# A change to a kernel

A Trainium2 kernel in Tile. Each change is traced through the code before it is run; then its result is given, and at the end why.

## The inputs

From the reference program:

~~~python
D_MODEL = 1024
BATCH = 1
SEQ = 256
DEPTH = 2
EPS = 1e-6
A_HEADS = 8
A_DHEAD = 64
A_QK = A_HEADS * 2 * A_DHEAD
A_V = A_HEADS * 2 * A_DHEAD
Q_BLOCK = 128
M_HEADS = 8
M_DQK = 64
M_DV = 128
M_QK = M_HEADS * M_DQK
M_V = M_HEADS * M_DV
CONV_K = 4
CHUNK = 64
F_BIAS_OFFSET = 3.0
D_FF = 2816
FFN_SCALE = 0.5
SPLIT_SIZES = [A_QK, A_QK, A_V, M_QK, M_QK, M_V, M_V, M_HEADS, M_HEADS, 2 * D_MODEL]
SPLIT_IDX = [int(v) for v in np.cumsum(SPLIT_SIZES)[:-1]]
C_IN = int(sum(SPLIT_SIZES))
kernel_name = "hybrid_diffattn_mlstm_macaron"
_drawn_inputs = setup_inputs
def setup_inputs(seed: int = 0) -> dict:
    key = jax.random.key(seed)
    ks = iter(jax.random.split(key, 32))
    L = DEPTH
    def nrm(shape, scale):
        return scale * jax.random.normal(next(ks), shape, jnp.float32)
    def gain(shape):
        return 1.0 + nrm(shape, 0.05)
    return {
        "x": nrm((BATCH, SEQ, D_MODEL), 1.0),
        "ffn1_norm_pre": gain((L, D_MODEL)),
        "ffn1_w_gu": nrm((L, D_MODEL, 2 * D_FF), D_MODEL ** -0.5),
        "ffn1_w_down": nrm((L, D_FF, D_MODEL), D_FF ** -0.5),
        "ffn1_norm_post": gain((L, D_MODEL)),
        "mix_norm_pre": gain((L, D_MODEL)),
        "w_in": nrm((L, D_MODEL, C_IN), D_MODEL ** -0.5),
        "attn_lam_q1": nrm((L, A_DHEAD), 0.1),
        "attn_lam_k1": nrm((L, A_DHEAD), 0.1),
        "attn_lam_q2": nrm((L, A_DHEAD), 0.1),
        "attn_lam_k2": nrm((L, A_DHEAD), 0.1),
        "attn_norm_w": gain((L, 2 * A_DHEAD)),
        "conv_w": nrm((L, CONV_K, 2 * M_QK), CONV_K ** -0.5),
        "conv_b": nrm((L, 2 * M_QK), 0.02),
        "igate_b": nrm((L, M_HEADS), 0.1),
        "fgate_b": F_BIAS_OFFSET + nrm((L, M_HEADS), 0.5),
        "mlstm_norm_w": gain((L, M_HEADS, M_DV)),
        "w_proj_a": nrm((L, A_V, D_MODEL), A_V ** -0.5),
        "w_proj_m": nrm((L, M_V, D_MODEL), M_V ** -0.5),
        "gate_b": nrm((L, 2 * D_MODEL), 0.01),
        "w_out": nrm((L, D_MODEL, D_MODEL), D_MODEL ** -0.5),
        "mix_norm_post": gain((L, D_MODEL)),
        "ffn2_norm_pre": gain((L, D_MODEL)),
        "ffn2_w_gu": nrm((L, D_MODEL, 2 * D_FF), D_MODEL ** -0.5),
        "ffn2_w_down": nrm((L, D_FF, D_MODEL), D_FF ** -0.5),
        "ffn2_norm_post": gain((L, D_MODEL)),
    }
def setup_inputs(seed=0):
    import zlib
    import numpy as np
    out = dict(_drawn_inputs(seed))
    spreads = {}
    factors = {'attn_lam_q2': 3.45, 'conv_b': 3.218, 'igate_b': 64.0, 'gate_b': 8.0}
    for name, (base, spread) in spreads.items():
        noise = np.random.default_rng([zlib.crc32(name.encode()), seed]).standard_normal(out[name].shape)
        drawn = base * np.exp(spread * noise) if base else spread * noise
        out[name] = __import__('jax').numpy.asarray(drawn.astype(out[name].dtype))
    for name, factor in factors.items():
        out[name] = (out[name] * factor).astype(out[name].dtype)
    return out
~~~

## The kernel

This version passes the check below. Parts that the changes do not touch are left out, as marked.

~~~python
import heapq
import math
from contextlib import ExitStack
import concourse.bass as bass
import concourse.tile as tile
from concourse import mybir
from concourse.masks import make_identity
from concourse._compat import with_exitstack
F32 = mybir.dt.float32
F32R = mybir.dt.float32r
BF16 = mybir.dt.bfloat16
AF = mybir.ActivationFunctionType
ALU = mybir.AluOpType
AX = mybir.AxisListType
P = 128
D = 1024
KD = D // P
T = 2
FF = 2816
FC = 256
NCH = FF // FC
# ... lines 22 to 28 stand in the diff
TR_NS = 107
ATT_STEP0 = 7000
ATT_STEP1 = 5000
REC_STEP = 3500
# ... lines 33 to 74 stand in the diff
    def _push(self, wait, gen, task):
        heapq.heappush(self.heap, (self.now + wait, self.count, gen, task))
        self.count += 1
    def step(self):
        ready, _, gen, task = heapq.heappop(self.heap)
        self.now = max(self.now, ready)
        try:
            cost, wait = next(gen)
        except StopIteration:
            task[0] = True
            return
        self.now += cost
        self._push(wait, gen, task)
    def ran(self, n):
# ... lines 89 to 94 stand in the diff
@with_exitstack
def kernel_body(ctx: ExitStack, tc: tile.TileContext, I, out):
# ... lines 97 to 104 stand in the diff
    raw_pool = ctx.enter_context(tc.tile_pool(name="raw", bufs=RAW_BUFS))
    hi_pool = ctx.enter_context(tc.tile_pool(name="whi", bufs=W_BUFS))
    lo_pool = ctx.enter_context(tc.tile_pool(name="wlo", bufs=W_BUFS))
    w4 = ctx.enter_context(tc.tile_pool(name="w4", bufs=5))
    wb = ctx.enter_context(tc.tile_pool(name="wb", bufs=2))
    w2 = ctx.enter_context(tc.tile_pool(name="w2", bufs=4))
    w1 = ctx.enter_context(tc.tile_pool(name="w1", bufs=6))
    sm = ctx.enter_context(tc.tile_pool(name="sm", bufs=3))
    acc = ctx.enter_context(tc.tile_pool(name="acc", bufs=4, space=bass.MemoryType.PSUM))
    mm = ctx.enter_context(tc.tile_pool(name="mm", bufs=2, space=bass.MemoryType.PSUM))
    tr = ctx.enter_context(tc.tile_pool(name="tr", bufs=2, space=bass.MemoryType.PSUM))
# ... lines 116 to 121 stand in the diff
        for c in range(NCH):
            for kp in range(KD // 2):
                src = [(guv[:, 2 * kp + j, :, c * FC:(c + 1) * FC], (j,)) for j in range(2)]
                W.add((l, n, "gu", c, kp), src, (2, 2, FC))
            for k in range(2 * c - 2, 2 * c if c < NCH - 1 else 2 * NCH):
                if k >= 0:
                    W.add((l, n, "dn", k), [(dn[k * P:(k + 1) * P, :], ())], (D,))
    C0 = dict(q=0, k=1024, v=2048, mq=3072, mk=3584, mv=4096, mo=5120, gate=6144, gl=6160)
    CHUNKS = [("q", 0), ("k", 0), ("va", 0), ("vg", 0), ("q", 1), ("k", 1), ("v", 1), ("mq", 0), ("mk", 0),
              ("mv", 0), ("mv", 1), ("mo", 0), ("mo", 1)]
    GLC = [("gl", 0), ("gl", 1), ("gl", 2), ("gl", 3)]
    SHAPES = {"va": (4, 256), "vg": (3, 272)}
    def add_chunk(l, c):
        w = I["w_in"][l].rearrange("(k p) c -> p k c", p=P)
        nk, n = SHAPES.get(c[0], (2, 512))
# ... lines 137 to 160 left out
    first_row = const.tile([KD, P], F32, name="first_row")
    for hh in range(2):
# ... lines 163 to 168 left out
    ident = const.tile([P, P], F32, name="ident")
# ... lines 170 to 184 left out
    cols = const.tile([P, L * COLS], F32, name="cols")
    lamn = const.tile([P, L], F32, name="lamn")
    gbias = const.tile([P, L, 2 * H], F32, name="gbias")
    def small_operands():
        rows = sm.tile([L * COLS, P], F32, tag="rows", name="rows", bufs=1)
        lamv = w2.tile([P, L, 4, 64], F32, tag="w2", name="lamv")
# ... lines 191 to 201 left out
        pc = tr.tile([P, 512], F32, tag="tr", name="pcols")
        nc.tensor.transpose(out=pc[:, :L * COLS], in_=rows, identity=ident[:L * COLS, :L * COLS])
        nc.vector.tensor_copy(cols, pc[:, :L * COLS])
        for l in range(L):
# ... lines 206 to 209 left out
            prod = w1.tile([P, 2, 64], F32, tag="w1", name=f"prod{l}")
            lv = lamv[:, l].rearrange("p (a b) d -> p a b d", b=2)
            nc.vector.tensor_tensor(prod, lv[:, :, 0, :], lv[:, :, 1, :], op=ALU.mult)
            nc.vector.reduce_sum(dots, prod, axis=AX.X)
            ex = sm.tile([P, 2], F32, tag="dots", name=f"lamexp{l}", bufs=2)
            nc.gpsimd.tensor_tensor(ex, econst[:, 0:2], dots, op=ALU.pow)
            nc.vector.scalar_tensor_tensor(lamn[:, l:l + 1], ex[:, 1:2], -lam_init, ex[:, 0:1],
                                           op0=ALU.add, op1=ALU.subtract)
        yield 107, 0
    def row(ap, nm):
# ... lines 220 to 234 stand in the diff
    def transposes(src, g, nm):
        pt = tr.tile([P, 4, P], F32, tag="tr", name=f"{nm}p{g}")
        for j in range(4):
            k = 4 * g + j
# ... lines 239 to 248 stand in the diff
            junk = w2.tile([P, 512], BF16, tag="junk", name=f"{nm}_j{hh}", bufs=2)
            nc.scalar.activation(junk, src[:, 512 * hh:512 * hh + 512], AF.Square, scale=scale,
                                 accum_out=ss[:, hh:hh + 1])
        return ss
    def rsqrt(dst, ss, eps, nm):
        v = sm.tile([P, 1], F32, tag="rv", name=f"{nm}_v")
        nc.gpsimd.tensor_scalar(v, ss[:, 0:1], ss[:, 1:2], eps, op0=ALU.add, op1=ALU.add)
        nc.gpsimd.tensor_tensor(dst, v, nhalf[:, 0:1], op=ALU.pow)
    def inverse_rms(t, rt, nm):
        ss = squares(x[:, t, :], 1.0 / 32.0, nm, range(2))
        rsqrt(rt[:, t:t + 1], ss, EPS, nm)
    class Sublayer:
        def __init__(self, i, post, pre):
            self.post_row, self.pre_row = post, pre
            self.nm = f"s{i + 1}"
        def begin(self):
# ... lines 265 to 271 stand in the diff
                self.pre = row(self.pre_row, f"{self.nm}pre")
        def prepare(self, t):
            if self.pre is not None:
                self.xp = w4.tile([P, D], F32, tag="w4", name=f"{self.nm}xp{t}")
                for hh in range(2):
                    s = slice(512 * hh, 512 * hh + 512)
                    nc.vector.tensor_tensor(self.xp[:, s], x[:, t, s], self.pre[:, s], op=ALU.mult)
            self.yw = w4.tile([P, D], F32, tag="w4", name=f"{self.nm}yw{t}")
            self.xw = w4.tile([P, D], F32, tag="w4", name=f"{self.nm}xw{t}") if self.pre is not None else None
# ... lines 281 to 288 left out
        def finish(self, t):
            r = sm.tile([P, 1], F32, tag="rr", name=f"{self.nm}r{t}")
            rsqrt(r, self.ss, 4.0 * EPS, f"{self.nm}y{t}")
            hs = [slice(512 * hh, 512 * hh + 512) for hh in range(2)]
            yw = self.yw
            def update(s):
                nc.vector.scalar_tensor_tensor(x[:, t, s], yw[:, s], r, x[:, t, s], op0=ALU.mult, op1=ALU.add)
            if self.pre is None:
                for s in hs:
# ... lines 298 to 321 stand in the diff
        for hh in halves:
            c = slice(512 * hh, 512 * hh + 512)
            mm3(y[hh], s, (w[0][:, c], w[1][:, c]), first, last)
    def dense_tail(ys, n, ks, operand, weights, prepare, half, finish):
        for t in range(T):
# ... lines 327 to 345 stand in the diff
                    flow.need(sub_in.tasks[t])
                xh, xl = sub_in.xT[t]
# ... lines 348 to 374 stand in the diff
                   lambda t, y, hh: so.half(t, y, hh, 1.0 / 16.0), so.finish)
    def mix(l, sub_in, so):
        cb = l * COLS
        rt = sub_in.rt
        rq = sm.tile([P, T], F32, tag="rq", name=f"rq{l}", bufs=2)
        rh = sm.tile([P, T], F32, tag="rh", name=f"rh{l}", bufs=2)
        def chunk(c, handle):
            nk, n = SHAPES.get(c[0], (2, 512))
# ... lines 383 to 406 stand in the diff
        joins = {}
# ... lines 408 to 423 stand in the diff
        nMl = sm.tile([H, 384], F32R, tag="nMl", name=f"nMl{l}", bufs=1)
        gtok = sm.tile([P, T, H], F32, tag="gtok", name=f"gtok{l}", bufs=1)
        em = sm.tile([P, T, H], F32, tag="em", name=f"em{l}", bufs=1)
        def gates():
            def s16(nm):
                return sm.tile([P, T, H], F32, tag="s16", name=f"{nm}{l}", bufs=8)
            fg = gsb[:, :, H:]
# ... lines 431 to 457 stand in the diff
                nc.vector.tensor_scalar_mul(nMh[:, dst], M[:, src], -1.0)
                nc.vector.scalar_tensor_tensor(nMl[:, dst], M[:, src], -1.0, nMh[:, dst].bitcast(F32),
# ... lines 460 to 476 stand in the diff
                nc.scalar.activation(dst, ps[:, 0:256], AF.Copy, scale=rt[:, t:t + 1])
                if half:
                    nc.vector.scalar_tensor_tensor(gsb[:, t, :], ps[:, 256:272], rt[:, t:t + 1], gbias[:, l, :],
                                                   op0=ALU.mult, op1=ALU.add)
            return handle
        def v1(t, ps):
# ... lines 483 to 494 stand in the diff
            joins[key] = joins.get(key, 0) + 1
            if joins[key] == n:
                tasks[key] = flow.spawn(then, wait)
        def attend(h, o):
            g, hh = divmod(h, 4)
# ... lines 500 to 524 stand in the diff
            nc.vector.scalar_tensor_tensor(ratio, sums[:, :, 0], lamn[:, l:l + 1], rec[:, :, 1],
                                           op0=ALU.mult, op1=ALU.mult)
            a = w1.tile([P, 3, P], F32, tag="w1", name=f"a{nm}")
            nc.vector.scalar_tensor_tensor(a[:, 0, :], p0[:, 1, :], ratio[:, 0:1], p0[:, 0, :],
# ... lines 529 to 559 stand in the diff
                for jp in range(2):
                    pt = tr.tile([P, 2, T * P], F32, tag="tr", name=f"{c[0]}p{l}_{jp}")
                    for j in range(2):
                        for t in range(T):
# ... lines 564 to 569 stand in the diff
                    for j in range(2):
                        i = base + 2 * jp + j
                        w[j] = [cols[:, cb + 8 * n + i:cb + 8 * n + i + 1] for n in range(4)]
                        bias = cols[:, cb + 32 + i:cb + 33 + i]
# ... lines 574 to 593 stand in the diff
            nc.gpsimd.memset(mv[g][:, :, :, P:], 1.0)
            def handle(t, ps):
                nc.scalar.activation(mv[g][:, t, :, 0:P], ps.rearrange("p (h d) -> p h d", h=4), AF.Copy,
                                     scale=rt[:, t:t + 1])
            return handle
        def recur(h):
            g, hh = divmod(h, 4)
            nm = f"{l}_{h}"
            A, S = (acc.tile([P, 512], F32, tag="acc", name=f"{n}{nm}") for n in ("zA", "zS"))
            nc.tensor.matmul(A[:, 0:384], lhsT=sel[0][:, h:h + 1].broadcast_to([H, P]), rhs=nMh, start=True, stop=False)
            nc.tensor.matmul(A[:, 0:384], lhsT=sel[0][:, h:h + 1].broadcast_to([H, P]), rhs=nMl, start=False, stop=True)
            r = slice(64 * (h % 2), 64 * (h % 2) + 64)
# ... lines 606 to 625 stand in the diff
            rc = sm.tile([P, T], F32, tag="rc", name=f"rc{nm}")
            nc.vector.reciprocal(rc, dn)
            if g not in hm:
                hm[g] = bt(f"hm{l}_{g}").rearrange("p (t h v) -> p t h v", t=T, h=4)
# ... lines 630 to 653 stand in the diff
                nc.scalar.activation(mo[g][:, t].rearrange("p h d -> p (h d)"), ps, AF.Tanh, scale=rh[:, t:t + 1])
                if t == 1:
                    join(("ym", g), 2, gated(g), 1000)
            return handle
        def spread(first, heads, start, step):
            for i, h in enumerate(heads):
                flow.spawn(first(h), start + step * i)
# ... lines 661 to 697 left out
        def to_ma(t, y, hh):
            s = slice(512 * hh, 512 * hh + 512)
            nc.scalar.copy(ma[t][:, s], y)
        def ma_tile(t):
            ma[t] = bt(f"ma{l}_{t}")
        dense_tail(*proj("w_proj_a", lambda t, k: tuple(z[:, t, k % 4, :] for z in yaT[k // 4]), [(), ()]),
# ... lines 704 to 719 stand in the diff
            if i < 2:
# ... lines 721 to 726 stand in the diff
        def merge(t, y, hh):
            s = slice(512 * hh, 512 * hh + 512)
            nc.vector.scalar_tensor_tensor(u[t][:, s], gm[t][:, s], 1.0, y, op0=ALU.add, op1=ALU.mult)
            nc.vector.tensor_tensor(u[t][:, s], u[t][:, s], ma[t][:, s], op=ALU.add)
        def merge_done(t):
            mT[t] = new_xT(t, f"mT{l}")
# ... lines 733 to 741 left out
    for i, (l, n) in enumerate(order):
        after = order[i + 1] if i + 1 < len(order) else None
        subs.append(Sublayer(i, I[norms[n][1]][l], I[norms[after[1]][0]][after[0]] if after else None))
    sub = Sublayer(-1, None, I["ffn1_norm_pre"][0])
# ... lines 746 to 766 stand in the diff
        so.begin()
        if n == 1:
            mix(l, sub, so)
        else:
            ffn(l, 1 if n == 0 else 2, sub, so)
        sub = so
# ... lines 773 to 795 left out
~~~

## The check

Each version is built for the chip and then run in the instruction-level simulator with its race detector on. The run must end, and the outputs must be finite and agree with the reference within bounds. A version can fail by a data race, a semaphore race, a deadlock, NaN or inf, wrong values, a read of memory that it has not written, or a refusal by the build. The simulator fills memory that was never written with NaN and refuses most reads of bytes that still belong to an earlier tile. Tile gives a tile its slot at its first write; tiles of one tag take their slots in the order in which the code first writes them, while other ready work may be reordered; a deadlock over slots is found when the kernel is built. The race detector takes semaphore waits and drains, with what follows from them, as order. Queue order serves between TensorE's matmuls and transposes, except in the row-tile case below; on another engine it does not order a compute instruction's write after an earlier compute instruction's read, whatever the distance. It also counts as data races, when nothing orders them, two engines on one PSUM bank and 32-partition quadrant, reads included; two matmuls from different row tiles of one tiling mode into one bank and quadrant; and two Pool instructions in which different Q7 cores both read or both write the same 16 partitions, the cores being counted from each operand's start partition. A wait on an engine's compute instruction covers its earlier compute instructions. Most reads of SBUF or PSUM bytes last written under another tensor's name are refused, padding included.

## Change 1, to the kernel above

~~~diff
--- before.py
+++ after.py
@@ -22,7 +22,7 @@
 H = 8
 EPS = 1e-6
 NEG = -1e30
-AHEAD = 4
+PACE = 1500
 RAW_BUFS = 5
 W_BUFS = 8
 MM_NS = 216
@@ -33,42 +33,60 @@
 COLS = 49
 class WeightStream:
     def __init__(self, nc, raw, hi, lo):
-        self.nc, self.raw, self.hi, self.lo = nc, raw, hi, lo
-        self.specs, self.index, self.done, self.next = [], {}, {}, 0
+        self.nc, self.raw_pool, self.hi, self.lo = nc, raw, hi, lo
+        self.specs, self.index, self.left, self.raws, self.done = [], {}, [], {}, {}
+        self.loaded = self.split = self.retired = 0
+        self.last = 0
     def add(self, key, src, dims):
         self.index[key] = len(self.specs)
         self.specs.append((src, dims))
-    def _emit(self, i):
+        self.left.append(T * math.prod(dims))
+    def _view(self, tile, dims):
+        names = "abc"[: len(dims)]
+        flat = tile[:, :math.prod(dims)]
+        return flat.rearrange(f"p ({' '.join(names)}) -> p {' '.join(names)}", **dict(zip(names, dims)))
+    def load_to(self, n):
+        while self.loaded < min(n, len(self.specs)):
+            i = self.loaded
+            src, dims = self.specs[i]
+            self.raws[i] = self.raw_pool.tile([P, D], F32, tag="raw", name=f"raw{i}")
+            dst = self._view(self.raws[i], dims)
+            for s, part in src:
+                self.nc.sync.dma_start(out=dst[(slice(None),) + part], in_=s)
+            self.loaded += 1
+    def split_to(self, n):
         nc = self.nc
-        src, dims = self.specs[i]
-        n = math.prod(dims)
-        names = "abc"[: len(dims)]
-        pat = f"p ({' '.join(names)}) -> p {' '.join(names)}"
-        sizes = dict(zip(names, dims))
-        raw = self.raw.tile([P, D], F32, tag="raw", name=f"raw{i}")
-        for s, part in src:
-            dst = raw[:, :n].rearrange(pat, **sizes)
-            nc.sync.dma_start(out=dst[(slice(None),) + part], in_=s)
-        hi = self.hi.tile([P, D], F32R, tag="whi", name=f"whi{i}")
-        lo = self.lo.tile([P, D], F32R, tag="wlo", name=f"wlo{i}")
-        step = n // 2 if i < 2 else n
-        for at in range(0, n, step):
-            c = slice(at, at + step)
-            nc.scalar.copy(hi[:, c], raw[:, c])
-            nc.vector.tensor_tensor(lo[:, c], raw[:, c], hi[:, c].bitcast(F32), op=ALU.subtract)
-        self.done[i] = (hi[:, :n].rearrange(pat, **sizes), lo[:, :n].rearrange(pat, **sizes))
-    def load_to(self, n):
-        while self.next < min(n, len(self.specs)):
-            self._emit(self.next)
-            self.next += 1
-    def get(self, key):
+        while self.split < min(n, len(self.specs)):
+            i = self.split
+            dims = self.specs[i][1]
+            m = math.prod(dims)
+            self.load_to(i + 1)
+            raw = self.raws.pop(i)
+            hi = self.hi.tile([P, D], F32R, tag="whi", name=f"whi{i}")
+            lo = self.lo.tile([P, D], F32R, tag="wlo", name=f"wlo{i}")
+            step = m // 2 if i < 2 else m
+            for at in range(0, m, step):
+                c = slice(at, at + step)
+                nc.scalar.copy(hi[:, c], raw[:, c])
+                nc.vector.tensor_tensor(lo[:, c], raw[:, c], hi[:, c].bitcast(F32), op=ALU.subtract)
+            self.done[i] = (self._view(hi, dims), self._view(lo, dims))
+            self.split += 1
+            self.load_to(self.split + RAW_BUFS)
+    def tick(self, now):
+        while self.retired < len(self.left) and self.left[self.retired] <= 0:
+            self.retired += 1
+        if now >= self.last + PACE and self.split < self.retired + W_BUFS:
+            self.split_to(self.split + 1)
+            self.last = now
+    def get(self, key, used):
         i = self.index[key]
-        self.load_to(i + AHEAD + 1)
+        self.split_to(i + 1)
+        self.left[i] -= used
         return self.done[i]
 class Flow:
-    def __init__(self):
-        self.now, self.heap, self.count = 0, [], 0
-    def spawn(self, gen, wait):
+    def __init__(self, weights):
+        self.now, self.heap, self.count, self.weights = 0, [], 0, weights
+    def spawn(self, gen, wait=0):
         task = [False]
         self._push(wait, gen, task)
         return task
@@ -89,6 +107,7 @@
         self.now += MM_NS * n
         while self.heap and self.heap[0][0] <= self.now:
             self.step()
+        self.weights.tick(self.now)
     def need(self, *tasks):
         while not all(t[0] for t in tasks):
             self.step()
@@ -97,8 +116,7 @@
     nc = tc.nc
     x_in = I["x"]
     L = I["w_in"].shape[0]
-    ctx.enter_context(tc.manual_schedule(engines={mybir.EngineType.PE}))
-    flow = Flow()
+    ctx.enter_context(tc.manual_schedule(engines={mybir.EngineType.PE, mybir.EngineType.Activation, mybir.EngineType.DVE}))
     const = ctx.enter_context(tc.tile_pool(name="const", bufs=1))
     big = ctx.enter_context(tc.tile_pool(name="big", bufs=13))
     xtp = ctx.enter_context(tc.tile_pool(name="xtp", bufs=1))
@@ -116,6 +134,7 @@
     def bt(nm, dt=F32, n=D):
         return big.tile([P, n], dt, tag="big", name=nm)
     W = WeightStream(nc, raw_pool, hi_pool, lo_pool)
+    flow = Flow(W)
     def add_ffn(l, n):
         gu, dn = I[f"ffn{n}_w_gu"][l], I[f"ffn{n}_w_down"][l]
         guv = gu.rearrange("(k p) (g f) -> p k g f", p=P, g=2)
@@ -220,15 +239,18 @@
         b = wb.tile([P, D], F32, tag="wb", name=nm)
         nc.sync.dma_start(out=b, in_=ap.partition_broadcast(P))
         return b
-    def split_out(dst_h, dst_l, src):
+    def split_out(dst_h, dst_l, src, ns):
         nc.scalar.copy(dst_h, src)
+        yield 0, 250 + ns
         nc.vector.tensor_tensor(dst_l, src, dst_h.bitcast(F32), op=ALU.subtract)
     def columns_split_out(dst_h, dst_l, src, w, nm):
         s = w2.tile([P, 4, P], F32, tag="w2", name=nm)
         nc.vector.tensor_tensor(s, src, w.unsqueeze(2).broadcast_to([P, 4, P]), op=ALU.mult)
-        split_out(dst_h, dst_l, s)
+        yield 0, 800
+        yield from split_out(dst_h, dst_l, s, 480)
     def scaled_split_out(dst_h, dst_l, src, w):
         nc.scalar.activation(dst_h, src, AF.Copy, scale=w)
+        yield 0, 800
         nc.vector.scalar_tensor_tensor(dst_l, src, w, dst_h.bitcast(F32), op0=ALU.mult, op1=ALU.subtract)
     def new_xT(t, nm):
         return tuple(xtp.tile([P, KD, P], F32R, tag=f"xT{p}{t}", name=f"{nm}{p}{t}") for p in "hl")
@@ -239,10 +261,15 @@
             nc.tensor.transpose(out=pt[:, j, :], in_=src[:, k * P:(k + 1) * P], identity=ident)
         return pt
     def transposed(src, xT, nm):
+        pts = []
         for g in range(2):
-            pt = transposes(src, g, nm)
-            split_out(xT[0][:, 4 * g:4 * g + 4, :], xT[1][:, 4 * g:4 * g + 4, :], pt)
-            yield 4 * TR_NS, 1200
+            pts.append(transposes(src, g, nm))
+            yield 4 * TR_NS, 200
+            nc.scalar.copy(xT[0][:, 4 * g:4 * g + 4, :], pts[g])
+        for g in range(2):
+            yield 0, 400
+            hi = xT[0][:, 4 * g:4 * g + 4, :]
+            nc.vector.tensor_tensor(xT[1][:, 4 * g:4 * g + 4, :], pts[g], hi.bitcast(F32), op=ALU.subtract)
     def squares(src, scale, nm, halves):
         ss = sm.tile([P, 2], F32, tag="ss", name=f"{nm}_ss")
         for hh in halves:
@@ -265,7 +292,7 @@
             self.post = self.pre = None
             if self.pre_row is not None:
                 self.rt = sm.tile([P, T], F32, tag="rt", name=f"{self.nm}rt", bufs=2)
-                self.xT, self.tasks = [None] * T, [None] * T
+                self.xT, self.tasks, self.rests = [None] * T, [None] * T, [[True]] * T
         def load(self):
             self.post = row(self.post_row, f"{self.nm}post")
             if self.pre_row is not None:
@@ -298,24 +325,30 @@
                     update(s)
                     nc.sync.dma_start(out=out[0, t * P:(t + 1) * P, s], in_=x[:, t, s])
                 return
-            for s in hs:
-                nc.vector.scalar_tensor_tensor(self.xw[:, s], self.xw[:, s], r, self.xp[:, s],
-                                               op0=ALU.mult, op1=ALU.add)
-            xw, xT = self.xw, new_xT(t, f"{self.nm}xT")
+            xw, xp, xT = self.xw, self.xp, new_xT(t, f"{self.nm}xT")
             def task():
+                yield 0, 1600
+                for s in hs:
+                    nc.vector.scalar_tensor_tensor(xw[:, s], xw[:, s], r, xp[:, s], op0=ALU.mult, op1=ALU.add)
+                yield 0, 900
                 yield from transposed(xw, xT, f"{self.nm}xT{t}")
+            def rest():
                 for s in hs:
                     update(s)
+                    yield 0, 900
                 inverse_rms(t, self.rt, f"{self.nm}n{t}")
             self.xT[t] = xT
-            self.tasks[t] = flow.spawn(task(), 2700)
+            self.tasks[t] = flow.spawn(task())
+            self.rests[t] = flow.spawn(rest(), 5500)
     def mm3(ps, s, w, first, last):
         sh, sl = s
         wh, wl = w
         nc.tensor.matmul(ps, lhsT=sh, rhs=wh, start=first, stop=False)
+        flow.ran(1)
         nc.tensor.matmul(ps, lhsT=sh, rhs=wl, start=False, stop=False)
+        flow.ran(1)
         nc.tensor.matmul(ps, lhsT=sl, rhs=wh, start=False, stop=last)
-        flow.ran(3)
+        flow.ran(1)
     def new_y(nm):
         return [acc.tile([P, 512], F32, tag="acc", name=f"{nm}_{hh}") for hh in range(2)]
     def dense(y, s, w, first, last, halves=(0, 1)):
@@ -327,19 +360,25 @@
             prepare(t)
             for hh in range(2):
                 for k in ks:
-                    dense(ys[t], operand(t, k), weights(k), k == 0, k == n - 1, (hh,))
+                    dense(ys[t], operand(t, k), weights(k, 512), k == 0, k == n - 1, (hh,))
                 half(t, ys[t][hh], hh)
             finish(t)
     def ffn(l, n, sub_in, so):
         ys = [new_y(f"y{l}{n}_{t}") for t in range(T)]
         hT = {}
         tasks = {}
-        def hidden(c, t, hh):
+        def hidden(c, t, ps, rt):
+            sg = w1.tile([P, FC], F32, tag="w1", name=f"sg{l}{n}_{c}_{t}")
+            nc.scalar.activation(sg, ps[:, 0:FC], AF.Silu, scale=rt)
+            yield 0, 600
+            hh = w1.tile([P, FC], F32, tag="w1", name=f"hh{l}{n}_{c}_{t}")
+            nc.vector.scalar_tensor_tensor(hh, ps[:, FC:], rt, sg, op0=ALU.mult, op1=ALU.mult)
+            yield 0, 900
             pt = tr.tile([P, 2, P], F32, tag="tr", name=f"hp{l}{n}_{c}_{t}")
             for j in range(2):
                 nc.tensor.transpose(out=pt[:, j, :], in_=hh[:, j * P:(j + 1) * P], identity=ident)
-            split_out(hT[c][0][:, t], hT[c][1][:, t], pt)
-            yield 2 * TR_NS, 0
+            yield 2 * TR_NS, 200
+            yield from split_out(hT[c][0][:, t], hT[c][1][:, t], pt, 264)
         def gu(c):
             for t in range(T):
                 if c == 0:
@@ -348,27 +387,25 @@
                 rt = sub_in.rt[:, t:t + 1]
                 ps = mm.tile([P, 512], F32, tag="mm", name=f"gu{l}{n}_{c}_{t}")
                 for k in range(KD):
-                    w = [p[:, k % 2].rearrange("p g f -> p (g f)") for p in W.get((l, n, "gu", c, k // 2))]
+                    w = [p[:, k % 2].rearrange("p g f -> p (g f)") for p in W.get((l, n, "gu", c, k // 2), 2 * FC)]
                     mm3(ps, (xh[:, k, :], xl[:, k, :]), w, k == 0, k == KD - 1)
+                if c == 0:
+                    flow.need(sub_in.rests[t])
                 if t == 0:
                     hT[c] = [big.tile([P, T, 2, P], F32R, tag="big", name=f"hT{p}{l}{n}_{c}") for p in "hl"]
-                sg = w1.tile([P, FC], F32, tag="w1", name=f"sg{l}{n}_{c}_{t}")
-                nc.scalar.activation(sg, ps[:, 0:FC], AF.Silu, scale=rt)
-                hh = w1.tile([P, FC], F32, tag="w1", name=f"hh{l}{n}_{c}_{t}")
-                nc.vector.scalar_tensor_tensor(hh, ps[:, FC:], rt, sg, op0=ALU.mult, op1=ALU.mult)
-                tasks[c, t] = flow.spawn(hidden(c, t, hh), 2500)
+                tasks[c, t] = flow.spawn(hidden(c, t, ps, rt))
         def operand(t, k):
             c, j = divmod(k, 2)
             flow.need(tasks[c, t])
             return hT[c][0][:, t, j, :], hT[c][1][:, t, j, :]
-        def weights(k):
-            return W.get((l, n, "dn", k))
+        def weights(k, used):
+            return W.get((l, n, "dn", k), used)
         for c in range(NCH):
             gu(c)
             if 1 <= c < NCH - 1:
                 for k in (2 * c - 2, 2 * c - 1):
                     for t in range(T):
-                        dense(ys[t], operand(t, k), weights(k), k == 0, False)
+                        dense(ys[t], operand(t, k), weights(k, D), k == 0, False)
             if c == 0:
                 so.load()
         dense_tail(ys, 2 * NCH, range(2 * NCH - 4, 2 * NCH), operand, weights, so.prepare,
@@ -383,24 +420,26 @@
             for t in range(T):
                 if c == CHUNKS[0]:
                     flow.need(sub_in.tasks[t])
-                    nc.vector.tensor_scalar_mul(rq[:, t:t + 1], rt[:, t:t + 1], 0.125)
-                    nc.vector.tensor_scalar_mul(rh[:, t:t + 1], rt[:, t:t + 1], 0.5)
                 xh, xl = sub_in.xT[t]
                 ps = mm.tile([P, 512], F32, tag="mm", name=f"in{l}_{c[0]}{c[1]}_{t}")
                 for k in range(KD):
-                    w = [p[:, k % nk] for p in W.get((l, "in", c, k // nk))]
+                    w = [p[:, k % nk] for p in W.get((l, "in", c, k // nk), n)]
                     mm3(ps[:, :n], (xh[:, k, :], xl[:, k, :]), w, k == 0, k == KD - 1)
+                if c == CHUNKS[0]:
+                    flow.need(sub_in.rests[t])
+                    nc.vector.tensor_scalar_mul(rq[:, t:t + 1], rt[:, t:t + 1], 0.125)
+                    nc.vector.tensor_scalar_mul(rh[:, t:t + 1], rt[:, t:t + 1], 0.5)
                 handle(t, ps)
         def proj(n, sT, tasks):
             ys = [new_y(f"{n}{l}_{t}") for t in range(T)]
             def operand(t, k):
                 flow.need(*tasks[t])
                 return sT(t, k)
-            def weights(k):
-                return W.get((l, n, k))
+            def weights(k, used):
+                return W.get((l, n, k), used)
             for t in range(T):
                 for k in range(KD // 2):
-                    dense(ys[t], operand(t, k), weights(k), k == 0, False)
+                    dense(ys[t], operand(t, k), weights(k, D), k == 0, False)
             return ys, KD, range(KD // 2, KD), operand, weights
         qT, kT, v, qk, mv, hm, mo, sel = ({} for _ in range(8))
         yaT, ymT = {}, {}
@@ -408,16 +447,17 @@
         tasks = {}
         def to_T(dst, scale, g, nm):
             dst[g] = bt(f"{nm}T{l}_{g}").rearrange("p (h q) -> p h q", h=4)
-            def turn(t, s):
+            def turn(t, ps):
+                s = w2.tile([P, 512], F32, tag="w2", name=f"{nm}{l}_{g}_{t}")
+                nc.scalar.activation(s, ps, AF.Copy, scale=scale[:, t:t + 1])
+                yield 0, 1100
                 pt = tr.tile([P, 4, P], F32, tag="tr", name=f"{nm}p{l}_{g}_{t}")
                 for j in range(4):
                     nc.tensor.transpose(out=pt[:, j, :], in_=s[:, j * P:(j + 1) * P], identity=ident)
+                yield 4 * TR_NS, 200
                 nc.vector.tensor_copy(dst[g][:, :, t * P:(t + 1) * P], pt)
-                yield 4 * TR_NS, 600
             def handle(t, ps):
-                s = w2.tile([P, 512], F32, tag="w2", name=f"{nm}{l}_{g}_{t}")
-                nc.scalar.activation(s, ps, AF.Copy, scale=scale[:, t:t + 1])
-                tasks[nm, g, t] = flow.spawn(turn(t, s), 2500)
+                tasks[nm, g, t] = flow.spawn(turn(t, ps))
             return handle
         gsb = sm.tile([P, T, 2 * H], F32, tag="gsb", name=f"gsb{l}", bufs=1)
         nMh = sm.tile([H, 384], F32R, tag="nMh", name=f"nMh{l}", bufs=1)
@@ -431,27 +471,33 @@
             na, e, d, s, s2, a, b, lf = (s16(n) for n in ("na", "ge", "gd", "gs", "gs2", "ga", "gb", "glf"))
             nc.vector.scalar_tensor_tensor(na, fg, -1.0, fg, op0=ALU.mult, op1=ALU.min)
             nc.gpsimd.tensor_tensor(e, econst.rearrange("p (t h) -> p t h", t=T), na, op=ALU.pow)
+            yield 0, 3500
             nc.vector.tensor_scalar_add(d, e, 2.0)
             nc.vector.reciprocal(d, d)
             nc.vector.tensor_tensor(s, e, d, op=ALU.mult)
+            yield 0, 300
             nc.vector.tensor_tensor(s2, s, s, op=ALU.mult)
             nc.vector.tensor_scalar_mul(a, s2, 1.0 / 15.0)
             for n in (13, 11, 9, 7, 5, 3):
+                yield 0, 300
                 nc.vector.scalar_tensor_tensor(b, a, 1.0 / n, s2, op0=ALU.add, op1=ALU.mult)
                 a, b = b, a
             nc.vector.scalar_tensor_tensor(b, a, 1.0, s, op0=ALU.add, op1=ALU.mult)
             nc.vector.tensor_scalar_min(na, fg, 0.0)
             nc.vector.scalar_tensor_tensor(lf, b, -2.0, na, op0=ALU.mult, op1=ALU.add)
-            yield 0, 12000
+            yield 0, 600
             gp = tr.tile([P, 512], F32, tag="tr", name=f"gp{l}")
             for t in range(T):
                 nc.tensor.transpose(out=gp[0:H, t * P:(t + 1) * P], in_=gsb[:, t, 0:H], identity=ident)
                 nc.tensor.transpose(out=gp[0:H, 256 + t * P:256 + (t + 1) * P], in_=lf[:, t, :], identity=ident)
             gT = w2.tile([H, 512], F32, tag="w2", name=f"gT{l}")
             F, g, M, m = (w1.tile([H, 256], F32, tag="w1", name=f"{n}{l}") for n in ("Fc", "gg", "Mx", "mt"))
+            yield 4 * TR_NS, 200
             nc.vector.tensor_copy(gT, gp[0:H, :])
+            yield 0, 800
             nc.vector.tensor_tensor_scan(F, ones_h, gT[:, 256:], 0.0, op0=ALU.mult, op1=ALU.add)
             nc.vector.tensor_tensor(g, gT[:, 0:256], F, op=ALU.subtract)
+            yield 0, 600
             nc.vector.tensor_tensor_scan(M, g, g, 0.0, op0=ALU.max, op1=ALU.max)
             nc.vector.tensor_tensor(m, F, M, op=ALU.add)
             for dst, src in ((slice(0, 256), slice(0, 256)), (slice(256, 384), slice(128, 256))):
@@ -460,17 +506,18 @@
                                                op0=ALU.mult, op1=ALU.subtract)
             sel[0] = sm.tile([H, H], F32R, tag="sel", name=f"sel{l}", bufs=1)
             nc.vector.tensor_copy(sel[0], ident[0:H, 0:H])
-            yield 4 * TR_NS, 6000
+            yield 0, 1500
             gp2 = tr.tile([P, 512], F32, tag="tr", name=f"gp2{l}")
             for t in range(T):
                 nc.tensor.transpose(out=gp2[:, t * H:(t + 1) * H], in_=g[:, t * P:(t + 1) * P],
                                     identity=ident[:H, :H])
                 nc.tensor.transpose(out=gp2[:, 16 + t * H:16 + (t + 1) * H], in_=m[:, t * P:(t + 1) * P],
                                     identity=ident[:H, :H])
+            yield 4 * TR_NS, 200
             nc.vector.tensor_copy(gtok.rearrange("p t h -> p (t h)"), gp2[:, 0:16])
             nc.scalar.activation(em.rearrange("p t h -> p (t h)"), gp2[:, 16:32], AF.Exp, scale=-1.0)
+            yield 0, 400
             nc.vector.tensor_scalar_mul(em, em, 32.0)
-            yield 4 * TR_NS, 1000
         def v0(half):
             def handle(t, ps):
                 dst = v[0][:, t, 2 * half:2 * half + 2, :].rearrange("p h d -> p (h d)")
@@ -483,12 +530,15 @@
             nc.scalar.activation(v[1][:, t].rearrange("p h d -> p (h d)"), ps, AF.Copy, scale=rt[:, t:t + 1])
         def group_norm(src, g, mul, eps, nm):
             sq = w4.tile([P, T, 4, P], F32, tag="w4", name=f"{nm}sq{l}_{g}")
+            yield 0, 200
             nc.scalar.activation(sq, src, AF.Square)
+            yield 0, 1200
             ss = sm.tile([P, 8], F32, tag="ss8", name=f"{nm}ss{l}_{g}")
             nc.vector.reduce_sum(ss, sq.rearrange("p t h v -> p (t h) v"), axis=AX.X)
             nc.vector.tensor_scalar(ss, ss, mul, eps, op0=ALU.mult, op1=ALU.add)
             r = sm.tile([P, 8], F32, tag="rr8", name=f"{nm}r{l}_{g}")
             nc.gpsimd.tensor_tensor(r, ss, nhalf[:, :8], op=ALU.pow)
+            yield 0, 3400
             nc.vector.tensor_tensor(src, src, r.rearrange("p (t h) -> p t h", t=T).unsqueeze(3).broadcast_to([P, T, 4, P]),
                                     op=ALU.mult)
         def join(key, n, then, wait):
@@ -500,25 +550,37 @@
             nm = f"{l}_{h}"
             q, k, va = qT[g], kT[g], v[g]
             S = [acc.tile([P, 512], F32, tag="acc", name=f"S{nm}_{mp}") for mp in range(2)]
-            for mp in range(2):
-                r = slice(64 * mp, 64 * mp + 64)
-                nc.tensor.matmul(S[mp][:, 0:2 * P], lhsT=q[r, hh, P:2 * P], rhs=k[r, hh, :], start=True, stop=True)
-                nc.tensor.matmul(S[mp][:, 2 * P:3 * P], lhsT=q[r, hh, 0:P], rhs=k[r, hh, 0:P], start=True, stop=True)
+            d1 = [S[mp][:, 0:2 * P] for mp in range(2)]
+            d0 = [S[mp][:, 2 * P:3 * P] for mp in range(2)]
             nmx = sm.tile([P, T, 2], F32, tag="nmx", name=f"nmx{nm}")
             p1 = w2.tile([P, 2, 2 * P], F32, tag="w2", name=f"p1{nm}")
             p0 = w1.tile([P, 2, P], F32, tag="w1", name=f"p0{nm}")
             sums = sm.tile([P, T, 2], F32, tag="sums", name=f"sums{nm}")
-            for mp in range(2):
-                d1 = S[mp][:, 0:2 * P]
-                d0 = S[mp][:, 2 * P:3 * P]
+            def scores(mp):
+                r = slice(64 * mp, 64 * mp + 64)
+                nc.tensor.matmul(S[mp][:, 0:2 * P], lhsT=q[r, hh, P:2 * P], rhs=k[r, hh, :], start=True, stop=True)
+                nc.tensor.matmul(S[mp][:, 2 * P:3 * P], lhsT=q[r, hh, 0:P], rhs=k[r, hh, 0:P], start=True, stop=True)
+            def maxima(mp):
                 dg = S[mp][:, P:3 * P].rearrange("p (b k) -> p b k", b=2)
                 nc.vector.tensor_tensor(dg, dg, qmask.unsqueeze(1).broadcast_to([P, 2, P]), op=ALU.add)
-                nc.vector.tensor_reduce(nmx[:, 1, mp:mp + 1], d1, axis=AX.X, op=ALU.max, negate=True)
-                nc.vector.tensor_reduce(nmx[:, 0, mp:mp + 1], d0, axis=AX.X, op=ALU.max, negate=True)
-                nc.scalar.activation(p1[:, mp, :], d1, AF.Exp, bias=nmx[:, 1, mp:mp + 1],
+                nc.vector.tensor_reduce(nmx[:, 1, mp:mp + 1], d1[mp], axis=AX.X, op=ALU.max, negate=True)
+                nc.vector.tensor_reduce(nmx[:, 0, mp:mp + 1], d0[mp], axis=AX.X, op=ALU.max, negate=True)
+            def exps(mp):
+                nc.scalar.activation(p1[:, mp, :], d1[mp], AF.Exp, bias=nmx[:, 1, mp:mp + 1],
                                      accum_out=sums[:, 1, mp:mp + 1])
-                nc.scalar.activation(p0[:, mp, :], d0, AF.Exp, bias=nmx[:, 0, mp:mp + 1],
+                nc.scalar.activation(p0[:, mp, :], d0[mp], AF.Exp, bias=nmx[:, 0, mp:mp + 1],
                                      accum_out=sums[:, 0, mp:mp + 1])
+            scores(0)
+            yield 640, 0
+            scores(1)
+            maxima(0)
+            yield 640, 200
+            maxima(1)
+            yield 0, 300
+            exps(0)
+            yield 0, 800
+            exps(1)
+            yield 0, 1000
             rec = sm.tile([P, T, 2], F32, tag="rec", name=f"rec{nm}")
             nc.vector.reciprocal(rec, sums)
             ratio = sm.tile([P, T], F32, tag="ratio", name=f"ratio{nm}")
@@ -529,31 +591,32 @@
                                            op0=ALU.mult, op1=ALU.add)
             nc.vector.scalar_tensor_tensor(a[:, 1:3, :].rearrange("p b k -> p (b k)"), p1[:, 1, :],
                                            ratio[:, 1:2], p1[:, 0, :], op0=ALU.mult, op1=ALU.add)
-            yield 1280, 7500
+            yield 0, 2000
             pt = tr.tile([P, 3, P], F32, tag="tr", name=f"apt{nm}")
             for j in range(3):
                 nc.tensor.transpose(out=pt[:, j, :], in_=a[:, j, :], identity=ident)
+            yield 3 * TR_NS, 200
             aT = w1.tile([P, 3, P], F32, tag="w1", name=f"aT{nm}")
             nc.scalar.copy(aT, pt)
-            yield 3 * TR_NS, 2600
+            yield 0, 900
             po = tr.tile([P, T, P], F32, tag="tr", name=f"po{nm}")
             nc.tensor.matmul(po[:, 0, :], lhsT=aT[:, 0, :], rhs=va[:, 0, hh, :], start=True, stop=True)
             nc.tensor.matmul(po[:, 1, :], lhsT=aT[:, 1, :], rhs=va[:, 0, hh, :], start=True, stop=False)
             nc.tensor.matmul(po[:, 1, :], lhsT=aT[:, 2, :], rhs=va[:, 1, hh, :], start=False, stop=True)
+            yield 640, 200
             nc.vector.tensor_tensor(o[:, :, hh, :], po, rec[:, :, 0:1].broadcast_to([P, T, P]), op=ALU.mult)
             join(("ya", g), 4, attended(g, o), 0)
-            yield 640, 0
         def attended(g, o):
-            group_norm(o, g, 1.0 / P, EPS, "on")
-            yield 0, 9000
+            yield from group_norm(o, g, 1.0 / P, EPS, "on")
+            yield 0, 1500
             yaT[g] = tuple(bt(f"ya{p}{l}_{g}", F32R).rearrange("p (t h q) -> p t h q", t=T, h=4) for p in "hl")
             for t in range(T):
                 pt = tr.tile([P, 4, P], F32, tag="tr", name=f"ypt{l}_{g}_{t}")
                 for j in range(4):
                     nc.tensor.transpose(out=pt[:, j, :], in_=o[:, t, j, :], identity=ident)
+                yield 4 * TR_NS, 200
                 yh, yl = (z[:, t].rearrange("p h q -> p (h q)") for z in yaT[g])
-                scaled_split_out(yh, yl, pt.rearrange("p h q -> p (h q)"), cols[:, cb + 40:cb + 41])
-                yield 4 * TR_NS, 0
+                yield from scaled_split_out(yh, yl, pt.rearrange("p h q -> p (h q)"), cols[:, cb + 40:cb + 41])
         def conv(c, base):
             s = w4.tile([P, T, 512], F32, tag="w4", name=f"{c[0]}{l}")
             def turn():
@@ -564,6 +627,7 @@
                             q = 2 * jp + j
                             nc.tensor.transpose(out=pt[:, j, t * P:(t + 1) * P], in_=s[:, t, q * P:(q + 1) * P],
                                                 identity=ident)
+                    yield 4 * TR_NS, 200
                     if base == 0:
                         qk[jp] = bt(f"qk{l}_{jp}").rearrange("p (i q) -> p i q", i=4)
                     ys, w = {}, {}
@@ -574,20 +638,23 @@
                         ys[j] = w1.tile([P, T * P], F32, tag="w1", name=f"cv{l}_{i}")
                         nc.scalar.activation(ys[j], pt[:, j, :], AF.Identity, scale=w[j][3], bias=bias)
                     for n in (2, 1, 0):
+                        yield 0, 800
                         for j in range(2):
                             o = 3 - n
                             nc.vector.scalar_tensor_tensor(ys[j][:, o:], pt[:, j, :T * P - o], w[j][n], ys[j][:, o:],
                                                            op0=ALU.mult, op1=ALU.add)
+                    yield 0, 1000
+                    th = w2.tile([P, 2, T * P], F32, tag="w2", name=f"ct{l}_{base}_{jp}")
                     for j in range(2):
-                        th = w1.tile([P, T * P], F32, tag="w1", name=f"ct{l}_{base}_{jp}{j}")
-                        nc.scalar.activation(th, ys[j], AF.Tanh, scale=0.5)
-                        nc.vector.scalar_tensor_tensor(qk[jp][:, base // 2 + j, :], th, 1.0, ys[j],
+                        nc.scalar.activation(th[:, j, :], ys[j], AF.Tanh, scale=0.5)
+                    yield 0, 700
+                    for j in range(2):
+                        nc.vector.scalar_tensor_tensor(qk[jp][:, base // 2 + j, :], th[:, j, :], 1.0, ys[j],
                                                        op0=ALU.add, op1=ALU.mult)
-                    yield 4 * TR_NS, 8000
             def handle(t, ps):
                 nc.scalar.activation(s[:, t, :], ps, AF.Copy, scale=rt[:, t:t + 1])
                 if t == 1:
-                    tasks[c[0]] = flow.spawn(turn(), 1500)
+                    tasks[c[0]] = flow.spawn(turn(), 1100)
             chunk(c, handle)
         def to_mv(g):
             mv[g] = bt(f"mv{l}_{g}", n=T * 4 * (P + 1)).rearrange("p (t h v) -> p t h v", t=T, h=4)
@@ -606,20 +673,24 @@
             qc, kc = qk[g][r, hh // 2, :], qk[g][r, 2 + hh // 2, :]
             nc.tensor.matmul(S[:, 0:256], lhsT=kc[:, 0:P], rhs=qc, start=True, stop=True)
             nc.tensor.matmul(S[:, 256:384], lhsT=kc[:, P:], rhs=qc[:, P:], start=True, stop=True)
+            yield 960, 200
             dg = A.rearrange("p (a b) -> p a b", a=2)[:, :, 0:P]
             nc.vector.tensor_tensor(dg, dg, smask.unsqueeze(1).broadcast_to([P, 2, P]), op=ALU.add)
+            yield 0, 500
             p = w1.tile([P, 384], F32, tag="w1", name=f"mp{nm}")
             nc.scalar.activation(p[:, 0:256], A[:, 0:256], AF.Exp, bias=gtok[:, 0, h:h + 1])
             nc.scalar.activation(p[:, 256:384], A[:, 256:384], AF.Exp, bias=gtok[:, 1, h:h + 1])
+            yield 0, 900
             ps = w1.tile([P, 384], F32, tag="w1", name=f"mps{nm}")
             nc.vector.tensor_tensor(ps, S[:, 0:384], p, op=ALU.mult)
-            yield 960, 4500
+            yield 0, 900
             m = mv[g]
             num = tr.tile([P, T, 256], F32, tag="tr", name=f"num{nm}")
             e = P + 1
             nc.tensor.matmul(num[:, 0, 0:e], lhsT=ps[:, 0:P], rhs=m[:, 0, hh, :], start=True, stop=True)
             nc.tensor.matmul(num[:, 1, 0:e], lhsT=ps[:, P:2 * P], rhs=m[:, 0, hh, :], start=True, stop=False)
             nc.tensor.matmul(num[:, 1, 0:e], lhsT=ps[:, 2 * P:], rhs=m[:, 1, hh, :], start=False, stop=True)
+            yield 640, 200
             dn = sm.tile([P, T], F32, tag="dn", name=f"dn{nm}")
             nc.vector.tensor_tensor(dn, num[:, :, P], em[:, :, h], op=ALU.max)
             nc.vector.scalar_tensor_tensor(dn, num[:, :, P], -1.0, dn, op0=ALU.mult, op1=ALU.max)
@@ -630,24 +701,22 @@
             nc.vector.tensor_tensor(hm[g][:, :, hh, :], num[:, :, 0:P], rc.unsqueeze(2).broadcast_to([P, T, P]),
                                     op=ALU.mult)
             join(("hm", g), 4, normed(g), 0)
-            yield 640, 0
         def normed(g):
-            group_norm(hm[g], g, 4.0 / P, 4.0 * EPS, "hn")
-            join(("ym", g), 2, gated(g), 5000)
-            yield 0, 0
+            yield from group_norm(hm[g], g, 4.0 / P, 4.0 * EPS, "hn")
+            join(("ym", g), 2, gated(g), 200)
         def gated(g):
             hs = hm[g].rearrange("p t h v -> p t (h v)")
             ms = mo[g].rearrange("p t h v -> p t (h v)")
             nc.vector.scalar_tensor_tensor(hs, ms, 1.0, hs, op0=ALU.add, op1=ALU.mult)
-            yield 0, 3500
+            yield 0, 1500
             ymT[g] = tuple(bt(f"ym{p}{l}_{g}", F32R).rearrange("p (t h q) -> p t h q", t=T, h=4) for p in "hl")
             for t in range(T):
                 pt = tr.tile([P, 4, P], F32, tag="tr", name=f"mpt{l}_{g}_{t}")
                 for j in range(4):
                     nc.tensor.transpose(out=pt[:, j, :], in_=hm[g][:, t, j, :], identity=ident)
+                yield 4 * TR_NS, 200
                 c = cb + 41 + 4 * g
-                columns_split_out(ymT[g][0][:, t], ymT[g][1][:, t], pt, cols[:, c:c + 4], f"yms{l}_{g}_{t}")
-                yield 4 * TR_NS, 0
+                yield from columns_split_out(ymT[g][0][:, t], ymT[g][1][:, t], pt, cols[:, c:c + 4], f"yms{l}_{g}_{t}")
         def to_mo(g):
             mo[g] = bt(f"mo{l}_{g}").rearrange("p (t h v) -> p t h v", t=T, h=4)
             def handle(t, ps):
@@ -704,16 +773,20 @@
                    ma_tile, to_ma, lambda t: None)
         def to_gate(i):
             s = slice(512 * (i % 2), 512 * (i % 2) + 512)
-            def handle(t, ps):
+            def gate(t, ps):
                 z = w2.tile([P, 512], F32, tag="w2", name=f"gz{l}_{i}_{t}")
                 nc.vector.scalar_tensor_tensor(z, ps, rt[:, t:t + 1], gb[i], op0=ALU.mult, op1=ALU.add)
+                yield 0, 1000
                 if i < 2:
                     nc.scalar.activation(z, z, AF.Tanh, scale=0.5)
+                    yield 0, 800
                     nc.vector.scalar_tensor_tensor(ma[t][:, s], z, 1.0, ma[t][:, s], op0=ALU.add, op1=ALU.mult)
                 else:
                     if i == 2:
                         gm[t] = bt(f"gm{l}_{t}")
                     nc.scalar.activation(gm[t][:, s], z, AF.Tanh, scale=0.5)
+            def handle(t, ps):
+                tasks["gate", i, t] = flow.spawn(gate(t, ps))
             return handle
         for i in range(4):
             chunk(("gl", i), to_gate(i))
@@ -721,6 +794,7 @@
                 gb.append(gate_row(i + 2))
         need_joined(("ym", 0))
         need_joined(("ym", 1))
+        flow.need(tasks["gate", 3, 0])
         mT, merged, u = [None] * T, [[None], [None]], {}
         def u_tile(t):
             u[t] = w4.tile([P, D], F32, tag="w4", name=f"mu{l}_{t}")
@@ -746,21 +820,28 @@
     sub.begin()
     first_cols = const.tile([P, KD], F32, name="first_cols")
     def first(t):
-        with tc.high_priority():
-            if t == 0:
-                pc = tr.tile([P, 512], F32, tag="tr", name="pfirst")
-                nc.tensor.transpose(out=pc[:, :KD], in_=first_row, identity=ident[:KD, :KD])
-                nc.vector.tensor_copy(first_cols, pc[:, :KD])
+        if t == 0:
+            pc = tr.tile([P, 512], F32, tag="tr", name="pfirst")
+            nc.tensor.transpose(out=pc[:, :KD], in_=first_row, identity=ident[:KD, :KD])
+            nc.vector.tensor_copy(first_cols, pc[:, :KD])
+        stages = []
+        for g in range(2):
+            pt = transposes(x[:, t, :], g, f"x0T{t}")
+            ks = slice(4 * g, 4 * g + 4)
+            yield 4 * TR_NS, 200 * t
+            stages.append(columns_split_out(sub.xT[t][0][:, ks, :], sub.xT[t][1][:, ks, :], pt, first_cols[:, ks],
+                                            f"x0s{t}{g}"))
+            yield next(stages[g])
+        for step in range(2):
             for g in range(2):
-                pt = transposes(x[:, t, :], g, f"x0T{t}")
-                ks = slice(4 * g, 4 * g + 4)
-                columns_split_out(sub.xT[t][0][:, ks, :], sub.xT[t][1][:, ks, :], pt, first_cols[:, ks], f"x0s{t}{g}")
+                yield next(stages[g], (0, 0))
         inverse_rms(t, sub.rt, f"n0{t}")
-        yield 8 * TR_NS, 0
     for t in range(T):
         sub.xT[t] = new_xT(t, "x0T")
         sub.tasks[t] = flow.spawn(first(t), 0 if t == 0 else 2600)
+    sub.rests = sub.tasks
     flow.need(sub.tasks[0])
+    W.split_to(2)
     flow.spawn(small_operands(), 40000)
     for i, (l, n) in enumerate(order):
         so = subs[i]
~~~

### Trace

**Step 1. The hunks in order.**
- Constants: `AHEAD` becomes `PACE = 1500`.
- `WeightStream`: loading (tag raw, 5) and splitting (whi/lo, 8) are separated; `tick` paces splits and `left` counts uses.
- `Flow`: `ran` calls `tick`; `spawn` gets a default wait.
- `manual_schedule` now covers PE, Activation and DVE.
- `split_out`, `columns_split_out`, `scaled_split_out`, `transposed` and `group_norm` become generators with yields (tags tr, w2, w4).
- `finish`: x update and statistics move to `rest`, tracked by `rests`.
- `mm3` advances time per matmul.
- `hidden`, `turn`, `gates`, `attend`, `attended`, `conv`, `recur`, `gated`, `gate` and `first` are staged; `ct` moves from w1 to w2.

**Step 2. Weight accounting.** A gu piece has `left = 2*2*2*256 = 2048`. It is fetched for two k and two t at `2 * FC = 512`, so 4 × 512 = 2048. A dn piece starts at 2 × 1024. Outside the tail it is fetched twice at `D`; in the tail four times at 512. An input piece of (2, 512) is fetched four times at 512. All reach zero, so `retired` advances. `add_chunk`'s vg dims are left out.

At most four pieces of a chunk are in use together, against 8 slots, so a forced `split_to(i + 1)` does not outrun `retired + 8`. Raw: after split i, `load_to(self.split + RAW_BUFS)` keeps 5 unsplit, and the slot reused is the one just read.

**Step 3. Early retirement.** `self.left[i] -= used` runs in `get`, before that use's matmuls. `flow.ran(1)` after the first of them can retire the piece and split into its slot. Is there a cycle? The ACT copy waits for the remaining matmuls on PE: two after a 512 get, five after a `D` get. A cycle needs a PE instruction emitted among them that depends on ACT or DVE work emitted after the split.

Data edges onto PE carry waits: `hh` then `yield 0, 900`, `ps` then 900, `aT` then 900, `turn` 1100. After a `D` get, the last `ran` before the sixth matmul is 4 × 216 = 864 ns past the tick, below 900. In the FFN, `hidden(c,1)` emits `hh` near 864 and its transposes near 1764; the first retirement tick in the following dense is near 7 × 216 = 1512, after `hh`. No cycle there. In mix the margin depends on other generators' costs moving `now`, so a narrow possibility stays open.

**Step 4. `columns_split_out` inside `first`.** The first `next` emits the multiply and yields 800. The second emits the ACT copy and yields 730. The third emits the subtraction and ends, returning the default `(0, 0)`. Both stages are fully consumed by `for step in range(2)`. The multiply has already released the tr tile. The two w2 tiles per t fit 4 slots.

**Step 5. w4 in a tail, 5 slots.** At t=1 six tiles could meet: xp0, yw0, xw0, xp1, yw1, xw1. After `finish(0)`, `task` starts at the first `ran` (216), becomes ready at 1816 and emits the `xw`/`xp` update near 1944. The first half of t=1 ends after 12 matmuls, at 2592. So the last read of xp0 precedes the first writes of yw1 and xw1, leaving five open. DVE, now in order, does not wait on a later instruction of its own. This one closes on the numbers.

**Step 6. Who writes `rt` before its readers?** `rest` ends with `inverse_rms`. In `gu`, `flow.need(sub_in.rests[t])` stands before `hidden` is spawned; in `chunk`, before `rq` and `rh` and before `handle`. Sublayer −1 sets `sub.rests = sub.tasks`, and `first` ends with `inverse_rms`. Later `prepare` reads x long after those needs.

**Step 7. tr, 2 slots, with in-order readers.** A cycle could come from a third tile whose reader on DVE or ACT precedes, in that engine's order, the reader that frees its slot. Most readers come 200 ns after their transposes, hence in opening order. Long holders are `conv` (about 2.8 µs), `attended` (about 1 µs more) and `transposed` (two tiles).
- FFN: successive `hidden` are at least 24 matmuls (5.2 µs) apart, so one tile is open when `small_operands` takes another.
- `transposed` for t=1 ends near 5 µs, before the next sublayer's first `hidden`.
- `conv`: mk's turn starts about a 10.4 µs chunk after mq's, whose last pt is released by about 8.8 µs.
- `attended(1)` can overlap mk's conv, but it starts only after all four heads of its group joined, so no `po` is the third tile; `recur` needs mk and mv first.

The spawn offsets of heads are left out, so this is near, not exact.

**Step 8. acc and w1.** `attend` holds two acc banks about 2.4 µs at steps of 7000 or 5000; `recur` holds two about 2.5 µs at 3500. One of each makes four. In w1, `gates` keeps F, g, M and m for a short time long before conv; `attend` adds about two; that is 6. Moving `ct` to w2 lessens the load.

**Step 9. `gate` and its rows.** `gate_row(i + 2)` is traced before `gate(i, 1)` reads `gb[i]`. Its DMA waits for that read; the read depends on `ps`, whose weights are already loaded, and on DVE order, where preceding splits use raw tiles loaded five ahead. Not circular. `gate(3, 1)` is not named in a need, but 48 matmuls of the next `proj` (over 10 µs) stand before `merge`, and its 1000 ns wait ends inside them.

**Step 10. Readers of staged results.** `turn` writes `qT` about 1.9 µs after its chunk, while heads need a later chunk's v. Conv's first jp finishes about 6 µs after mk, before the mv 0 chunk is done. `normed` joins `ym` only after `group_norm` ends.

**Step 11. PSUM sharing.** In `transposed` the DVE subtraction of a bank reads ACT's `hi` and so follows its copy. In `conv`, ACT and DVE read the same pt tile; the Trainium skill makes even read against read a collision, and the layer's bank tracking orders two engines within one tensor. The two score maps use different row tiles but separate acc banks. No new operand breaks an engine rule: `ct` stays SBUF, and Pool never gets PSUM.

**Step 12. Weighing.** No certain fault was found. The leading risk is a build-time slot cycle, from early retirement or from tr in mix, now that three queues are fixed. The riskiest new access is the w4 reuse in the tail, closed by `nc.vector.scalar_tensor_tensor(xw[:, s], xw[:, s], r, xp[:, s]` being emitted before the first half of t=1 ends. The forecast is a pass, with deadlock as the alternative.

Verdict before the run: it passes the check (chance of passing: 66 in 100).

### Result

The version passed the check.

## Why change 1 passed

A near version read memory that it had not written, or went out of bounds:

~~~text
RuntimeError: Attempt to read data for sbuf tensor s1rt_204 (id: 41) accessed memory that's uninitialized
~~~

From that version to this one:

~~~diff
--- before.py
+++ after.py
@@ -293,5 +293,5 @@
             if self.pre_row is not None:
                 self.rt = sm.tile([P, T], F32, tag="rt", name=f"{self.nm}rt", bufs=2)
-                self.xT, self.tasks = [None] * T, [None] * T
+                self.xT, self.tasks, self.rests = [None] * T, [None] * T, [[True]] * T
         def load(self):
             self.post = row(self.post_row, f"{self.nm}post")
@@ -340,5 +340,5 @@
             self.xT[t] = xT
             self.tasks[t] = flow.spawn(task())
-            flow.spawn(rest(), 6500)
+            self.rests[t] = flow.spawn(rest(), 5500)
     def mm3(ps, s, w, first, last):
         sh, sl = s
@@ -390,4 +390,6 @@
                     w = [p[:, k % 2].rearrange("p g f -> p (g f)") for p in W.get((l, n, "gu", c, k // 2), 2 * FC)]
                     mm3(ps, (xh[:, k, :], xl[:, k, :]), w, k == 0, k == KD - 1)
+                if c == 0:
+                    flow.need(sub_in.rests[t])
                 if t == 0:
                     hT[c] = [big.tile([P, T, 2, P], F32R, tag="big", name=f"hT{p}{l}{n}_{c}") for p in "hl"]
@@ -419,6 +421,4 @@
                 if c == CHUNKS[0]:
                     flow.need(sub_in.tasks[t])
-                    nc.vector.tensor_scalar_mul(rq[:, t:t + 1], rt[:, t:t + 1], 0.125)
-                    nc.vector.tensor_scalar_mul(rh[:, t:t + 1], rt[:, t:t + 1], 0.5)
                 xh, xl = sub_in.xT[t]
                 ps = mm.tile([P, 512], F32, tag="mm", name=f"in{l}_{c[0]}{c[1]}_{t}")
@@ -426,4 +426,8 @@
                     w = [p[:, k % nk] for p in W.get((l, "in", c, k // nk), n)]
                     mm3(ps[:, :n], (xh[:, k, :], xl[:, k, :]), w, k == 0, k == KD - 1)
+                if c == CHUNKS[0]:
+                    flow.need(sub_in.rests[t])
+                    nc.vector.tensor_scalar_mul(rq[:, t:t + 1], rt[:, t:t + 1], 0.125)
+                    nc.vector.tensor_scalar_mul(rh[:, t:t + 1], rt[:, t:t + 1], 0.5)
                 handle(t, ps)
         def proj(n, sT, tasks):
@@ -836,4 +840,5 @@
         sub.xT[t] = new_xT(t, "x0T")
         sub.tasks[t] = flow.spawn(first(t), 0 if t == 0 else 2600)
+    sub.rests = sub.tasks
     flow.need(sub.tasks[0])
     W.split_to(2)
~~~

The easiest place to break was the per-token scale `rt`. The change moves `inverse_rms(t, self.rt, ...)` out of `task`, where it followed the transposes and so was covered by a need on `tasks[t]`, and into `rest`, a separately timed generator. Tile takes its dependencies from the traced code, so a reader emitted before that write has nothing to wait for.

The near version spawned `rest` unnamed at 6500. Two `yield 0, 900` follow, so `inverse_rms` is emitted about 8300 ns after `finish`. The mixer needed only `tasks[t]`, then read `rt` at once in `tensor_scalar_mul(rq[:, t:t + 1], ...)`. For t=0 only the 24 tail matmuls of t=1 (5184 ns), plus some transposes, lie between. The message names `s1rt_204`, the scale that the first sublayer hands to the first mixer; likely this multiply is the reader, though the message names no instruction.

This version stores `self.rests[t]`, and the mixer calls `flow.need(sub_in.rests[t])` after its matmuls and before `rq`, `rh` and `handle`. `gu` has the same line before `hidden`. The shorter delay alone, 5500 + 1800 = 7300, would not guarantee the order (not run). The rule, that a read of never-written bytes can fail a version, comes from the check and the message.

On a chip. No chip run of this version is shown, and a pass in the simulator leaves that open.

The trace in hindsight. Step 6 decided it: it names `rest`, both needs and `sub.rests = sub.tasks`. Step 12 nevertheless ranked the w4 reuse as the riskiest access, while the near run points to `rt`.

Step 7 is false in "about 2.8 µs": from its transposes `conv` holds a tile for 428 + 200 + 3 × 800 = 3028 ns, which its own 8.8 µs also implies. Step 8 is false in "about 2.4 µs": `attend` emits `exps(1)` after 640 + 840 + 300 + 800 = 2580 ns.

The pass settles the doubts of steps 3, 7 and 8 about slot cycles for this build. Step 1 is false in saying that `transposed` becomes a generator: before the change it already held `yield 4 * TR_NS, 1200`. Step 2 left vg's dims open, and steps 7 and 8 rested on left-out spawn offsets.

To carry over. When a write moves into a separately scheduled generator, check that every reader is emitted after that write, as an explicit need on that generator ensures, since a delay alone does not guarantee that the write is traced first.
